# A change to a kernel

A Trainium2 kernel in raw Bass. Each change is traced through the code before it is run; then its result is given, and at the end why.

## The inputs

From the reference program:

~~~python
D_MODEL = 1024
BATCH = 1
SEQ = 1024
DEPTH = 1
CHUNK = 64
HEAD_DIM = 64
A_Q_HEADS = 8
A_KV_HEADS = 2
A_GROUP = A_Q_HEADS // A_KV_HEADS
A_WINDOW = 128
A_BAND = A_WINDOW // CHUNK
B_HEADS = 8
B_LEFT_CHUNKS = 8
B_BAND = B_LEFT_CHUNKS + 1
B_REL_CLIP = 256
T5_BUCKETS = 32
T5_MAX_DIST = 128
D_FF = 4 * D_MODEL
EPS = 1e-6
SCALE = HEAD_DIM ** -0.5
NEG = -1e30
A_Q_W = A_Q_HEADS * HEAD_DIM
A_KV_W = A_KV_HEADS * HEAD_DIM
B_W = B_HEADS * HEAD_DIM
MIX_W = A_Q_W + B_W
IN_W = A_Q_W + 2 * A_KV_W + 3 * B_W
kernel_name = "hybrid_swa_sink_chunked_relbias_block"
_drawn_inputs = setup_inputs
def setup_inputs(seed: int = 0) -> dict:
    key = jax.random.key(seed)
    ks = jax.random.split(key, 14)
    f32 = jnp.float32
    nrm = lambda k, shp, sc: jax.random.normal(k, shp, f32) * sc
    return {
        "x": nrm(ks[0], (BATCH, SEQ, D_MODEL), 1.0),
        "w_in": nrm(ks[1], (DEPTH, D_MODEL, IN_W), D_MODEL ** -0.5),
        "b_in": nrm(ks[2], (DEPTH, IN_W), 0.02),
        "w_out": nrm(ks[3], (DEPTH, MIX_W, D_MODEL), MIX_W ** -0.5),
        "sinks": nrm(ks[4], (DEPTH, A_Q_HEADS), 0.5),
        "t5_bias": nrm(ks[5], (T5_BUCKETS, A_Q_HEADS), 0.2),
        "rel_table": nrm(ks[6], (DEPTH, 2 * B_REL_CLIP + 1, B_HEADS), 0.2),
        "g_pre_mix": 1.0 + nrm(ks[7], (DEPTH, D_MODEL), 0.05),
        "g_post_mix": 1.0 + nrm(ks[8], (DEPTH, D_MODEL), 0.05),
        "g_pre_mlp": 1.0 + nrm(ks[9], (DEPTH, D_MODEL), 0.05),
        "g_post_mlp": 1.0 + nrm(ks[10], (DEPTH, D_MODEL), 0.05),
        "w_up": nrm(ks[11], (DEPTH, D_MODEL, D_FF), D_MODEL ** -0.5),
        "w_down": nrm(ks[12], (DEPTH, D_FF, D_MODEL), D_FF ** -0.5),
    }
def setup_inputs(seed=0):
    import zlib
    import numpy as np
    out = dict(_drawn_inputs(seed))
    spreads = {}
    factors = {'sinks': 8.0}
    for name, (base, spread) in spreads.items():
        noise = np.random.default_rng([zlib.crc32(name.encode()), seed]).standard_normal(out[name].shape)
        drawn = base * np.exp(spread * noise) if base else spread * noise
        out[name] = __import__('jax').numpy.asarray(drawn.astype(out[name].dtype))
    for name, factor in factors.items():
        out[name] = (out[name] * factor).astype(out[name].dtype)
    return out
~~~

## The kernel

This version passes the check below. Parts that the changes do not touch are left out, as marked.

~~~python
import math
from contextlib import ExitStack
import numpy as np
import concourse.bass as bass
from concourse import mybir
P = 128
D = 1024
SEQ = 1024
T = SEQ // P
KT = D // P
HD = 64
FF = 4 * D
EPS = 1e-6
# ... lines 14 to 16 left out
AK, AV, BV, BQ, BK = 4, 5, 6, 10, 14
FC = 256
NCH = FF // FC
HALF = SEQ // 2
KH = KT // 2
ORDER = (0, 4, 1, 5, 2, 3, 6, 7)
STEADY = (1, 2, 6, 7, 5, 4, 3)
# ... lines 24 to 33 stand in the diff
UNITS = 2 * T
WO_UNITS = (4, 5, 6, 7, 10, 11, 12, 13)
# ... lines 36 to 41 left out
def weights_at(c, p):
    return 7 * (c // 2) + WEIGHTS.index(p) + 1
# ... lines 44 to 53 left out
def build(nc, x, w_in, b_in, w_out, sinks, t5, rel, g_pre_mix, g_post_mix, g_pre_mlp, g_post_mlp,
# ... lines 55 to 59 left out
    def sem(name):
        return ctx.enter_context(nc.semaphore(name))
    with ctx:
# ... lines 63 to 87 left out
        def unit(name, u, shape, dt=F32):
            return sb(name, 2 * u, shape, dt)
        b1_hi = unit("b1_hi", 32, [P, KT, HALF], F32R)
        b1_lo = unit("b1_lo", 40, [P, KT, HALF], F32R)
        xr = sb("xr", 128, [P, 2, D])
        hs = sb("hs", 136, [P, 2, D])
        mixr_hi = sb("mixr_hi", 144, [P, 2, KT, P], F32R)
        mixr_lo = sb("mixr_lo", 152, [P, 2, KT, P], F32R)
        gy = sb("gy", 200, [P, D])
        raw = unit("raw", 88, [P, 2, KT, P])
        b_raw, b_lo = ({p: unit(f"{n}{p}", u, [P, KH, HALF], dt) for p, u in ((3, 48), (5, 52), (6, 56), (7, 60), (4, 84))}
                       for n, dt in (("b_raw", F32), ("b_lo", F32R)))
        b_hi = {p: unit(f"b_hi{p}", u, [P, KH, HALF], F32R) for p, u in ((3, 92), (5, 0), (6, 4), (7, 8), (4, 88))}
        up_raw = [unit("up_raw0", 80, [P, KT, FC]), unit("up_raw1", 96, [P, KT, FC])]
# ... lines 102 to 106 left out
        stage = [unit(f"stage{m}", 64 + m, [P, HALF]) for m in range(8)]
        A11, A12, A22, S1, S2, S3, S4, A21 = stage
# ... lines 109 to 112 left out
        sm_hi, sm_lo, tm_hi, tm_lo = ([unit(f"{n}{r}", ring_units[r][i], [P, HALF], F32R) for r in range(RING)]
                                  for i, n in enumerate(("sm_hi", "sm_lo", "tm_hi", "tm_lo")))
        sm_raw, tm_raw = ([unit(f"{n}{r}", ring_units[r][i], [P, HALF]) for r in range(RING)]
                        for i, n in ((1, "sm_raw"), (3, "tm_raw")))
        w11_units = (82, 83, 96, 97, 98, 99, 0, 1, 2, 3, 4, 5, 6, 7, 8, 9)
        w21_units = (10, 11, 12, 13, 14, 15, 30, 31, 48, 49, 50, 51, 52, 53, 54, 55)
        w22_units = (56, 57, 58, 59, 60, 61, 62, 63, 72, 73, 74, 75, 76, 77, 78, 79)
        w12_units = (64, 65, 66, 67, 68, 69, 70, 71, 84, 85, 86, 87, 88, 89, 90, 91)
# ... lines 121 to 127 stand in the diff
        small = sb("small", 207, [P, 160])
        bcol = small[:, 0:18]
        g1 = small[:, 18:26]
        g2 = small[:, 26:34]
        sink = small[:, 34:42]
        ss1, std1, var1, ya1, rs1 = (small[:, 42 + 8 * n:50 + 8 * n] for n in range(5))
# ... lines 134 to 136 left out
        ss2, std2, var2, ya2, rs2 = (small[:, 92 + 4 * n:96 + 4 * n] for n in range(5))
# ... lines 138 to 141 left out
        ps = ctx.enter_context(nc.psum_tensor("ps", [P, 8, 512], F32))
        def two(b):
            return ps[:, b:b + 2, :].rearrange("p b n -> p (b n)")
# ... lines 145 to 201 left out
        ssb, vb = small[:, 116:120], small[:, 120:124]
# ... lines 203 to 207 left out
        s_y = sem("y_ready")
        s_ssq = sem("sumsq2_ready")
        s_std2 = sem("std2_ready")
        s_ch2 = sem("rstd2_step")
        s_yn = sem("y_normed")
        s_x1 = sem("x1_ready")
        s_x1st = [sem(f"x1_stored{n}") for n in range(2)]
        s_h = sem("h2_rows_ready")
        s_t2 = sem("h2_transposed")
# ... lines 217 to 219 left out
        s_b22 = sem("b22_copied")
        s_tt1 = sem("t1_columns_formed")
# ... lines 222 to 224 left out
        s_blo = {p: sem(f"b_lo{p}_ready") for p in (3, 5, 6, 7, 4)}
        s_up = [sem(f"up_landed{n}") for n in range(2)]
        s_wsum = sem("up_weight_sums_ready")
        s_whi = [sem(f"up_hi_ready{n}") for n in range(2)]
        s_wlo = [sem(f"up_lo_ready{n}") for n in range(2)]
        s_prod = sem("up_products_made")
        s_p1s = sem("p1_copied")
        s_u2 = sem("u2_combined")
        s_u3 = sem("u3_combined")
        s_u4 = sem("u4_combined")
        s_c = {m: sem(f"c{m}_combined") for m in (11, 12, 21, 22)}
        s_u = {m: sem(f"u{m}_squared") for m in (11, 12, 21, 22)}
        s_usum = sem("u_sums_ready")
        s_ust = [sem(f"u_matrix{m}_stored") for m in range(7)]
        s_sl = [sem(f"s_landed{r}") for r in range(RING)]
        s_w11 = [sem(f"w11_landed{r}") for r in range(3)]
        s_wl = [sem(f"down_weights_landed{r}") for r in range(RING)]
        s_shi = sem("s_hi_ready")
        s_slo = sem("s_lo_ready")
        s_tsum = sem("down_weight_sums_ready")
# ... lines 245 to 250 stand in the diff
        s_yg = sem("y_scaled")
        s_ssf = sem("sumsq3_ready")
        s_ssh = sem("sumsq3_of_d1_ready")
# ... lines 254 to 261 stand in the diff
        s_out = sem("out_stored")
# ... lines 263 to 270 stand in the diff
            nc.vector.tensor_scalar(var, ss, 1.0 / D, EPS, ALU.mult, ALU.add).then_inc(chain, 1)
            nc.vector.reciprocal(ya, std).then_inc(chain, 1)
            dve.wait_ge(chain, done + 2)
            nc.vector.tensor_tensor(rs, ya, ya, ALU.mult).then_inc(chain, 1)
            dve.wait_ge(chain, done + 3)
            nc.vector.tensor_tensor(rs, rs, var, ALU.mult).then_inc(chain, 1)
# ... lines 277 to 280 left out
        STEP = 6
        block = ctx.enter_context(nc.Block())
        @block.sync
        def _(sp):
# ... lines 285 to 363 left out
            for pos in range(T):
                s, t = pos % 2, ORDER[pos]
                if pos == T - 2:
                    sp.wait_ge(s_mh, T)
                    sp.wait_ge(s_ml, T)
                    sp.dma_start(up_raw[1][:], w_up[1]).then_inc(s_up[1], 16)
                sp.wait_ge(s_x1, pos + 1)
                sp.dma_start(x1_dram[t * P:(t + 1) * P, :], xr[:, s]).then_inc(s_x1st[s], 16)
                if pos + 2 < T:
                    t = ORDER[pos + 2]
                    sp.wait_ge(s_x1st[s], 16 * (pos // 2 + 1))
# ... lines 375 to 387 stand in the diff
                    for r in range(RING):
                        sp.wait_ge(s_ust[0], 16 * (r + 1))
                        sp.dma_start(sm_raw[r][:], u_dram[0, r]).then_inc(s_sl[r], 16)
# ... lines 391 to 426 stand in the diff
            for t in range(T):
                if t < 4:
                    sp.wait_ge(s_o, t + 1)
                else:
                    sp.wait_ge(s_olast, t - 3)
                sp.dma_start(out[t * P:(t + 1) * P, :], xf[t][:]).then_inc(s_out, 16)
            sp.wait_ge(s_out, 16 * T)
        @block.gpsimd
        def _(pool):
# ... lines 436 to 493 left out
            pool.wait_ge(s_y, T)
            weight_sums(1)
            for c in range(2, NCH):
                u_sums(c - 2)
# ... lines 498 to 525 stand in the diff
            for b in range(4):
                pool.wait_ge(s_ssf, 5 + b)
                nc.gpsimd.tensor_tensor(y[:, 4 + b, 0:HALF], y[:, 4 + b, 0:HALF], gf[:, 0:HALF], ALU.mult).then_inc(s_yg, 1)
        @block.scalar
        def _(act):
# ... lines 531 to 640 left out
            def group0_hi(pos):
# ... lines 642 to 645 left out
                for k in range(KT):
                    nc.scalar.activation(raw[:, j % 2, k], two(4)[:, k * P:(k + 1) * P], ACT.Copy, scale=g2[:, k:k + 1]
                                         ).then_inc(s_raw, 1)
                act.wait_ge(s_raw, KT * (j + 1))
                nc.scalar.activation(b1_hi[:, :, j * P:(j + 1) * P], raw[:, j % 2], ACT.Copy).then_inc(s_b1hi, 1)
            def group1_b22(pos):
# ... lines 652 to 658 stand in the diff
                if ORDER[pos] < 4:
                    group0_hi(pos)
                else:
                    group1_b22(pos)
            def b_hi_part(p, part):
                cols = (slice(0, 256), slice(256, 512), slice(0, 512))[part]
                tiles = (2, 4, 4)[part]
                if p == 3:
                    act.wait_ge(s_b22, tiles)
                elif p == 5:
                    act.wait_ge(s_tt1, tiles)
                elif p == 6:
                    act.wait_ge(s_ts2, tiles)
                else:
                    act.wait_ge(s_ts, 2 * tiles)
                nc.scalar.activation(b_hi[p][:, :, cols], b_raw[p][:, :, cols], ACT.Copy).then_inc(s_bhi[p], 1)
            def w_hi(c, ps_):
                s = c % 2
                w = up_raw[s]
                for p in ps_:
                    if p in (1, 2, 4):
                        act.wait_ge(s_up[s], 16 * (c // 2 + 1))
                        src = {1: w[:, 0:KH, 0:P], 2: w[:, KH:KT, 0:P], 4: w[:, KH:KT, P:FC]}[p]
                    else:
                        act.wait_ge(s_wsum, 4 * c + {5: 1, 6: 2, 7: 3, 3: 4}[p])
                        src = wc_raw[s][p][:]
                    if c >= 2 and p == 1:
                        act.wait_ge(s_prod, chunk_made(c - 2))
                    nc.scalar.activation(wc_hi[s][p][:], src, ACT.Copy).then_inc(s_whi[s], 1)
            def out_norm(pos, between, before_h):
                s = pos % 2
                act.wait_ge(s_y, pos + 1)
                nc.scalar.activation(two(6), two(2 * s), ACT.Square, accum_out=ss2[:, s:s + 1]).then_inc(s_ssq, 1)
                act.wait_ge(s_ssq, 2 * pos + 1)
                nc.scalar.activation(std2[:, s:s + 1], ss2[:, s:s + 1], ACT.Sqrt, bias=epsc, scale=1.0 / D
                                     ).then_inc(s_std2, 1)
                between()
                act.wait_ge(s_x1, pos + 1)
                nc.scalar.activation(two(6), xr[:, s], ACT.Square, accum_out=ss2[:, 2 + s:3 + s]).then_inc(s_ssq, 1)
                act.wait_ge(s_ssq, 2 * pos + 2)
                nc.scalar.activation(std2[:, 2 + s:3 + s], ss2[:, 2 + s:3 + s], ACT.Sqrt, bias=epsc, scale=1.0 / D
                                     ).then_inc(s_std2, 1)
                before_h()
                act.wait_ge(s_ch2, STEP * (2 * pos + 2))
                nc.scalar.activation(hs[:, s], xr[:, s], ACT.Copy, scale=rs2[:, 2 + s:3 + s]).then_inc(s_h, 1)
# ... lines 704 to 714 left out
            for pos in range(T - 2):
                out_norm(pos, lambda: next_tiles(pos), nothing)
            def first_weights():
                transposed(T - 3)
                act.wait_ge(s_wofree, 1)
                w_hi(0, (1, 2))
# ... lines 721 to 742 stand in the diff
                    act.wait_ge(s_c[11], c)
# ... lines 744 to 776 stand in the diff
                act.wait_ge(s_ssf, 5 + b)
                nc.scalar.activation(std1[:, 4 + b:5 + b], ss1[:, 4 + b:5 + b], ACT.Sqrt, bias=vb[:, b:b + 1], scale=1.0 / D
                                     ).then_inc(s_stdf, 1)
            for n in range(STEPS2):
                q, c, r = n // NCH, n % NCH, n % RING
                act.wait_ge(s_sl[r], 16 * (n // RING + 1))
# ... lines 783 to 806 stand in the diff
        @block.vector
        def _(dve):
            nc.vector.memset(epsc, EPS).then_inc(s_ch1, 1)
# ... lines 810 to 926 left out
            def transposed(pos):
                g, j = group(pos)
                cols = slice(j * P, (j + 1) * P)
                if g == 0:
                    dve.wait_ge(s_b1hi, j + 1)
                    nc.vector.tensor_tensor(b1_lo[:, :, cols], raw[:, j % 2], b1_hi[:, :, cols].bitcast(F32), ALU.subtract
                                            ).then_inc(s_b1lo, 1)
                    return
                dve.wait_ge(s_t2, pos + 1)
# ... lines 936 to 942 stand in the diff
                dve.wait_ge(s_b22, j + 1)
                nc.vector.tensor_tensor(b_raw[6][:, :, cols], b_raw[3][:, :, cols], b_raw[5][:, :, cols], ALU.subtract
                                        ).then_inc(s_ts2, 1)
                dve.wait_ge(s_ts2, j + 1)
                nc.vector.tensor_tensor(b_raw[7][:, :, cols], b_raw[6][:, :, cols], raw[:, j % 2, 0:KH], ALU.subtract
# ... lines 948 to 950 left out
            def b_lo_part(p, part):
                cols = (slice(0, 256), slice(256, 512), slice(0, 512))[part]
                dve.wait_ge(s_bhi[p], (1, 2, 1)[part])
                if p in (3, 5):
                    dve.wait_ge(s_ts2, (2, 4, 4)[part])
                elif p == 6:
                    dve.wait_ge(s_ts, (4, 8, 8)[part])
                nc.vector.tensor_tensor(b_lo[p][:, :, cols], b_raw[p][:, :, cols], b_hi[p][:, :, cols].bitcast(F32),
                                        ALU.subtract).then_inc(s_blo[p], 1)
            def w_lo(c, ps_):
                s = c % 2
                w = up_raw[s]
                for p in ps_:
                    src = {1: w[:, 0:KH, 0:P], 2: w[:, KH:KT, 0:P], 4: w[:, KH:KT, P:FC]}[p] if p in (1, 2, 4) else wc_raw[s][p][:]
                    dve.wait_ge(s_whi[s], weights_at(c, p))
                    if p in (5, 6):
                        dve.wait_ge(s_wsum, 4 * c + {5: 2, 6: 4}[p])
                    nc.vector.tensor_tensor(wc_lo[s][p][:], src, wc_hi[s][p][:].bitcast(F32), ALU.subtract
                                            ).then_inc(s_wlo[s], 1)
# ... lines 970 to 986 stand in the diff
                     rs2[:, two_])
            def nothing():
# ... lines 989 to 998 left out
            for pos in range(T - 1):
# ... lines 1000 to 1021 stand in the diff
                    dve.wait_ge(s_usum, 4 * (c - 1) + {11: 3, 12: 3, 21: 4, 22: 1}[m])
                    if m != 12:
                        dve.wait_ge(s_ust[{11: 0, 21: 1, 22: 2}[m]], 16 * c)
                if m == 11:
                    dve.wait_ge(s_p1s, c + 1)
# ... lines 1027 to 1043 left out
            def sum_u2(c):
                dve.wait_ge(s_p1s, c + 1)
                dve.wait_ge(s_prod, MADE[c, 6])
                if c >= 1:
                    dve.wait_ge(s_u3, c)
                    dve.wait_ge(s_u4, c)
                nc.vector.tensor_tensor(u2[:], up_bank(c, 6), p1s[:], ALU.add).then_inc(s_u2, 1)
            def sum_u3(c):
                dve.wait_ge(s_u2, c + 1)
                dve.wait_ge(s_prod, MADE[c, 7])
                if c >= 1:
                    dve.wait_ge(s_c[22], c)
                    dve.wait_ge(s_c[21], c)
                nc.vector.tensor_tensor(u3[:], up_bank(c, 7), u2[:], ALU.add).then_inc(s_u3, 1)
            def sum_u4(c):
                dve.wait_ge(s_u2, c + 1)
                dve.wait_ge(s_prod, MADE[c, 5])
# ... lines 1061 to 1067 stand in the diff
            combine(0, 11)
            sum_u2(0)
# ... lines 1070 to 1080 stand in the diff
            sum_u4(1)
# ... lines 1082 to 1119 stand in the diff
                done = STEP * (b + 1)
                dve.wait_ge(s_stdf, 2 + b)
                nc.vector.scalar_tensor_tensor(out=var, in0=ss, scalar=1.0 / D, in1=vb[:, b:b + 1], op0=ALU.mult, op1=ALU.add
                                               ).then_inc(s_chf, 1)
                nc.vector.reciprocal(ya, std).then_inc(s_chf, 1)
                dve.wait_ge(s_chf, done + 2)
# ... lines 1126 to 1128 left out
                dve.wait_ge(s_chf, done + 4)
                nc.vector.tensor_scalar(rs, rs, -0.5, 1.5, ALU.mult, ALU.add).then_inc(s_chf, 1)
                dve.wait_ge(s_chf, done + 5)
                nc.vector.tensor_tensor(rs, rs, ya, ALU.mult).then_inc(s_chf, 1)
                dve.wait_ge(s_chf, done + 6)
                dve.wait_ge(s_ygh, 4)
# ... lines 1135 to 1172 stand in the diff
        @block.tensor
        def _(pe):
            def three(out, w_hi_, w_lo_, x_hi_, x_lo_, start, stop):
                pe.matmul(out, w_hi_, x_hi_, start=start, stop=False)
                pe.matmul(out, w_hi_, x_lo_, start=False, stop=False)
                return pe.matmul(out, w_lo_, x_hi_, start=False, stop=stop)
# ... lines 1179 to 1306 left out
            def out_tile(pos, low_first=False, between=None):
# ... lines 1308 to 1312 left out
                if low_first:
# ... lines 1314 to 1319 left out
                    for blk in range(2):
                        for k in range(KT):
# ... lines 1322 to 1324 left out
                            last = pe.matmul(ps[:, 2 * s + blk, :], mixr_lo[:, s, k], wo_hi[:, k, cols],
                                             start=False, stop=(k == KT - 1))
                else:
                    for blk in range(2):
                        cols = slice(blk * 512, blk * 512 + 512)
                        for k in range(KT):
                            last = three(ps[:, 2 * s + blk, :], mixr_hi[:, s, k], mixr_lo[:, s, k],
                                         wo_hi[:, k, cols], wo_lo[:, k, cols], k == 0, k == KT - 1)
                last.then_inc(s_y, 1)
            def h_transposes(pos):
# ... lines 1335 to 1347 stand in the diff
                out_tile(pos)
                if pos >= 2:
                    h_transposes(pos - 2)
            out_tile(T - 1, low_first=True, between=lambda: h_transposes(T - 3))
            def product(c, p):
# ... lines 1353 to 1372 left out
                for k in range(KH):
# ... lines 1374 to 1377 left out
                    last = three(up_bank(c, p), wc_hi[s][p][:, k], wc_lo[s][p][:, k], *moving, k == 0, k == KH - 1)
                last.then_inc(s_prod, 1)
            pe.wait_ge(s_b1lo, 4)
            pe.wait_ge(s_yn, T - 1)
            product(0, 1)
            h_transposes(T - 2)
            product(0, 2)
            pe.wait_ge(s_yn, T)
# ... lines 1386 to 1414 stand in the diff
            for b in range(4):
                for n in range(STEPS2 - RING, STEPS2):
                    last = down_step(n, (b,), False, n == STEPS2 - 1)
                last.then_inc(s_dn, 1)
def kernel(x, w_in, b_in, w_out, sinks, t5_bias, rel_table, g_pre_mix, g_post_mix, g_pre_mlp, g_post_mlp,
           w_up, w_down):
# ... lines 1421 to 1441 left out
        "w_up": tiles(a(w_up)[0], P, FC),
# ... lines 1443 to 1454 left out
~~~

## The check

Each version is built for the chip and then run in the instruction-level simulator with its race detector on. The run must end, and the outputs must be finite and agree with the reference within bounds. A version can fail by a data race, a semaphore race, a deadlock, NaN or inf, wrong values, a read of memory that it has not written, or a refusal by the build. The simulator fills memory that was never written with NaN and refuses most reads of bytes that still belong to an earlier tile.

## Change 1, to the kernel above

~~~diff
--- before.py
+++ after.py
@@ -24,10 +24,12 @@
 SEQUENCE = [(0, 1), (0, 2), (1, 1), (1, 2), (0, 5), (0, 6), (1, 5), (0, 7), (0, 4), (0, 3), (1, 6), (1, 7), (1, 4), (1, 3)
             ] + [(c, p) for c in range(2, NCH) for p in STEADY]
 MADE = {cp: n + 1 for n, cp in enumerate(SEQUENCE)}
-WEIGHTS = (1, 2, 4, 5, 6, 7, 3)
-DOWN = (1, 2, 3, 7, 5, 6, 4)
+WEIGHTS = (1, 2, 5, 6, 7, 4, 3)
+DOWN = (1, 2, 3, 5, 6, 7, 4)
 STORED = {1: 0, 2: 1, 4: 2, 5: 3, 6: 4, 7: 5, 3: 6}
 STEPS2 = 7 * NCH
+DOWN_LOADS = [(0, c) for c in range(NCH)] + [(k, c) for c in range(NCH) for k in (2, 1)]
+LOADED = {kc: n for n, kc in enumerate(DOWN_LOADS)}
 RING = 4
 A_KEYS, B_KEYS = 2, 5
 LA, LB = 384, 768
@@ -121,7 +123,7 @@
         w11, w21, w22, w12 = ([unit(f"{n}_{c}", u, [P, HALF]) for c, u in enumerate(us)]
                               for n, us in (("w11", w11_units), ("w21", w21_units), ("w22", w22_units), ("w12", w12_units)))
         y = unit("y", 32, [P, T, D])
-        xf = [unit(f"xf{t}", u, [P, D]) for t, u in enumerate((82, 96, 98, 0, 2, 4, 6, 8))]
+        xf = [unit(f"xf{t}", u, [P, D]) for t, u in enumerate((56, 58, 60, 62, 72, 74, 76, 78))]
         gf = unit("gf", 92, [P, D])
         dump = unit("dump", 94, [P, D])
         ident = sb("ident", 206.5, [P, P])
@@ -245,6 +247,7 @@
         s_thi = sem("t_hi_ready")
         s_tlo = sem("t_lo_ready")
         s_dn = sem("down_steps_made")
+        s_ycp = sem("down_products_copied")
         s_yev = sem("down_products_added")
         s_gf = sem("gf_landed")
         s_xf = sem("xf_landed")
@@ -254,8 +257,7 @@
         s_vb = sem("var3_of_d1_ready")
         s_stdf = sem("std3_ready")
         s_chf = sem("rstd3_step")
-        s_yr = sem("group0_y_scaled")
-        s_ogf = sem("group0_y_times_g")
+        s_yg0 = sem("group0_y_times_g")
         s_ygh = sem("group1_d1_times_g")
         s_o = sem("group0_out_ready")
         s_olast = sem("group1_out_ready")
@@ -263,8 +265,13 @@
         u_dram = nc.dram_tensor("u_matrices", (7, NCH, P, HALF), F32).ap()
         def mix_rows(g):
             return mix.rearrange("p (q g) k n -> p g q k n", g=2)[:, g]
+        def turned(pos):
+            return two(6 if pos == T - 1 else 4)
         def up_bank(c, p):
             return ps[:, (MADE[c, p] - 1) % 8, :]
+        down_weights = (w11, w21, w22, w12, w12, w11, w21)
+        def down_bank(q, b):
+            return ps[:, 4 * (q % 2) + b, :]
         def group(pos):
             return ORDER[pos] // 4, ORDER[pos] % 4
         def rstd(dve, chain, done, ss, std, var, ya, rs):
@@ -375,13 +382,6 @@
                     sp.wait_ge(s_h, pos + 1)
                     sp.dma_start(xr[:, s], x[t * P:(t + 1) * P, :]).then_inc(s_xr[s], 16)
             for c in range(NCH):
-                if c >= 1:
-                    for m in (3, 4, 5, 6):
-                        sp.wait_ge(s_usum, 4 * (c - 1) + m - 2)
-                        sp.dma_start(u_dram[m, c - 1], stage[m][:]).then_inc(s_ust[m], 16)
-                if c + 2 < NCH:
-                    sp.wait_ge(s_wlo[c % 2], weights_at(c, 3))
-                    sp.dma_start(up_raw[c % 2][:], w_up[c + 2]).then_inc(s_up[c % 2], 16)
                 if c == NCH - 1:
                     sp.wait_ge(s_prod, chunk_made(c - 1))
                     sp.wait_ge(s_wlo[1], weights_at(NCH - 1, 3))
@@ -391,36 +391,56 @@
                         sp.dma_start(w11[r][:], w_down[r, :, 0, 0:HALF]).then_inc(s_w11[0], 16)
                     for r in (4, 5):
                         sp.dma_start(w11[r][:], w_down[r, :, 0, 0:HALF]).then_inc(s_w11[0], 16)
+                if c >= 1:
+                    for m in (3, 4, 5, 6):
+                        sp.wait_ge(s_usum, 4 * (c - 1) + m - 2)
+                        sp.dma_start(u_dram[m, c - 1], stage[m][:]).then_inc(s_ust[m], 16)
+                if c + 2 < NCH:
+                    sp.wait_ge(s_wlo[c % 2], weights_at(c, 3))
+                    sp.dma_start(up_raw[c % 2][:], w_up[c + 2]).then_inc(s_up[c % 2], 16)
                 sp.wait_ge(s_u[11], c + 1)
                 sp.dma_start(u_dram[0, c], A11[:]).then_inc(s_ust[0], 16)
                 sp.wait_ge(s_u[22], c + 1)
                 sp.dma_start(u_dram[2, c], A22[:]).then_inc(s_ust[2], 16)
-                sp.wait_ge(s_u[21], c + 1)
-                sp.dma_start(u_dram[1, c], A12[:]).then_inc(s_ust[1], 16)
+                if c < NCH - 1:
+                    sp.wait_ge(s_u[21], c + 1)
+                    sp.dma_start(u_dram[1, c], A12[:]).then_inc(s_ust[1], 16)
+            def load_down_weights(i):
+                kind, c = DOWN_LOADS[i]
+                if i >= RING:
+                    sp.wait_ge(s_wl[i % RING], 16 * (i // RING))
+                if (kind, c) == (1, 0):
+                    for m in (2, 0, 1, 3, 4, 5, 6):
+                        sp.wait_ge(s_ust[m], 16 * NCH)
+                src = (w_down[c, :, 1, 0:HALF], w_down[c, :, 0, HALF:D], w_down[c, :, 1, HALF:D])[kind]
+                sp.dma_start((w21, w12, w22)[kind][c][:], src).then_inc(s_wl[i % RING], 16)
             sp.wait_ge(s_prod, len(SEQUENCE))
-            for c in range(6, NCH):
-                sp.dma_start(w11[c][:], w_down[c, :, 0, 0:HALF]).then_inc(s_w11[1 if c < 10 else 2], 16)
-            for m in (3, 4, 5, 6):
-                sp.wait_ge(s_usum, 4 * (NCH - 1) + m - 2)
-                sp.dma_start(u_dram[m, NCH - 1], stage[m][:]).then_inc(s_ust[m], 16)
+            for c in range(6, 10):
+                sp.dma_start(w11[c][:], w_down[c, :, 0, 0:HALF]).then_inc(s_w11[1], 16)
+            loaded = 0
             for n in range(RING, STEPS2):
                 q, c = n // NCH, n % NCH
                 m = STORED[DOWN[q]]
                 sp.wait_ge(s_ust[m], 16 * (c + 1))
                 sp.wait_ge(s_dn, n - RING + 1)
                 sp.dma_start(sm_raw[n % RING][:], u_dram[m, c]).then_inc(s_sl[n % RING], 16)
-                if n < RING + 3 * NCH:
-                    c, r = (n - RING) % NCH, (n - RING) // NCH
-                    if r == 2 and c == 0:
-                        for i in (2, 3, 4, 5, 6, 0, 1):
-                            sp.wait_ge(s_ust[i], 16 * NCH)
-                    src = (w_down[c, :, 1, 0:HALF], w_down[c, :, 1, HALF:D], w_down[c, :, 0, HALF:D])[r]
-                    if n >= 2 * RING:
-                        sp.wait_ge(s_wl[n % RING], 16 * (n // RING - 1))
-                    sp.dma_start((w21, w22, w12)[r][c][:], src).then_inc(s_wl[n % RING], 16)
+                if n == RING:
+                    for c in range(10, NCH):
+                        sp.dma_start(w11[c][:], w_down[c, :, 0, 0:HALF]).then_inc(s_w11[2], 16)
+                    sp.wait_ge(s_u[21], NCH)
+                    sp.dma_start(u_dram[1, NCH - 1], A12[:]).then_inc(s_ust[1], 16)
+                if n == RING + 3:
+                    for m in (3, 4, 5, 6):
+                        sp.wait_ge(s_usum, 4 * (NCH - 1) + m - 2)
+                        sp.dma_start(u_dram[m, NCH - 1], stage[m][:]).then_inc(s_ust[m], 16)
+                if n > RING + 3:
+                    for _ in range(1 + n % 2):
+                        if loaded < len(DOWN_LOADS):
+                            load_down_weights(loaded)
+                            loaded += 1
                 if n == 4 * NCH:
                     sp.dma_start(gf[:], bass.AP(g_post_mlp.tensor, 0, [[0, P], [1, D]])).then_inc(s_gf, 16)
-                if n == 5 * NCH + 4:
+                if n == 4 * NCH + 4:
                     sp.wait_ge(s_tsum, 2 * NCH)
                     for t in range(T):
                         sp.dma_start(xf[t][:], x1_dram[t * P:(t + 1) * P, :]).then_inc(s_xf, 16)
@@ -498,28 +518,7 @@
                 weight_sums(c)
             u_sums(NCH - 2)
             u_sums(NCH - 1)
-            for n in range(3 * NCH, STEPS2):
-                q, c = n // NCH, n % NCH
-                if q == 3:
-                    pool.wait_ge(s_wl[c % RING], 16 * ((2 * NCH + c) // RING + 1))
-                    pool.wait_ge(s_dn, n - RING + 1)
-                    nc.gpsimd.tensor_tensor(tm_raw[n % RING][:], w22[c][:], w12[c][:], ALU.subtract).then_inc(s_tsum, 1)
-                elif q == 4:
-                    pool.wait_ge(s_tsum, n - 3 * NCH - NCH + 1)
-                    nc.gpsimd.tensor_tensor(w12[c][:], w12[c][:], w11[c][:], ALU.subtract).then_inc(s_tsum, 1)
-                elif q == 5:
-                    pool.wait_ge(s_tlo, n - NCH + 1)
-                    nc.gpsimd.tensor_tensor(w12[c][:], w22[c][:], w12[c][:], ALU.subtract).then_inc(s_tsum, 1)
-                else:
-                    pool.wait_ge(s_tlo, n - NCH + 1)
-                    nc.gpsimd.tensor_tensor(w12[c][:], w12[c][:], w21[c][:], ALU.subtract).then_inc(s_tsum, 1)
             pool.wait_ge(s_gf, 16)
-            pool.wait_ge(s_xf, 16 * T)
-            for t in range(4):
-                pool.wait_ge(s_yr, t + 1)
-                nc.gpsimd.tensor_tensor(y[:, t], y[:, t], gf[:], ALU.mult).then_inc(s_ogf, 1)
-                pool.wait_ge(s_ogf, t + 1)
-                nc.gpsimd.tensor_tensor(xf[t][:], xf[t][:], y[:, t], ALU.add).then_inc(s_o, 1)
             for b in range(4):
                 pool.wait_ge(s_ssh, b + 1)
                 nc.gpsimd.tensor_tensor(y[:, 4 + b, HALF:D], y[:, 4 + b, HALF:D], gf[:, HALF:D], ALU.mult).then_inc(s_ygh, 1)
@@ -652,7 +651,7 @@
                 j = ORDER[pos] - 4
                 act.wait_ge(s_t2, pos + 1)
                 for k in range(KH):
-                    last = nc.scalar.activation(b_raw[3][:, k, j * P:(j + 1) * P], two(4)[:, (KH + k) * P:(KH + k + 1) * P],
+                    last = nc.scalar.activation(b_raw[3][:, k, j * P:(j + 1) * P], turned(pos)[:, (KH + k) * P:(KH + k + 1) * P],
                                                 ACT.Copy, scale=g2[:, KH + k:KH + k + 1])
                 last.then_inc(s_b22, 1)
             def transposed(pos):
@@ -721,22 +720,22 @@
             def last_between():
                 act.wait_ge(s_y, T)
                 w_hi(1, (1, 2))
-                b_hi_part(5, 0)
             def last_before_h():
                 transposed(T - 2)
-                b_hi_part(6, 0)
-                b_hi_part(7, 0)
             out_norm(T - 2, lambda: next_tiles(T - 2), first_weights)
             out_norm(T - 1, last_between, last_before_h)
-            b_hi_part(3, 0)
-            w_hi(0, (4, 5, 6))
+            b_hi_part(5, 0)
+            w_hi(0, (5,))
             transposed(T - 1)
             b_hi_part(5, 1)
-            b_hi_part(6, 1)
-            b_hi_part(7, 1)
-            b_hi_part(3, 1)
-            w_hi(0, (7, 3))
+            b_hi_part(6, 2)
+            w_hi(0, (6,))
+            b_hi_part(7, 2)
+            w_hi(1, (5,))
+            w_hi(0, (7, 4))
             b_hi_part(4, 2)
+            b_hi_part(3, 2)
+            w_hi(0, (3,))
             def copy_p1(c):
                 act.wait_ge(s_prod, MADE[c, 1])
                 if c >= 1:
@@ -744,33 +743,29 @@
                     act.wait_ge(s_u2, c)
                 nc.scalar.activation(p1s[:], up_bank(c, 1), ACT.Copy).then_inc(s_p1s, 1)
             copy_p1(0)
-            w_hi(1, (4, 5))
+            w_hi(1, (6, 7, 4, 3))
             copy_p1(1)
-            w_hi(1, (6, 7, 3))
-            w_hi(2, (1, 2, 4, 5, 6, 7, 3))
+            w_hi(2, WEIGHTS)
             for c in range(2, NCH):
                 copy_p1(c)
                 if c + 1 < NCH:
-                    w_hi(c + 1, (1, 2, 4, 5, 6, 7, 3))
+                    w_hi(c + 1, WEIGHTS)
             def square_group0(t):
-                act.wait_ge(s_yev, 41 + t)
+                act.wait_ge(s_yev, 13 + t)
                 if t:
                     act.wait_ge(s_ssf, t)
                 nc.scalar.activation(dump[:], y[:, t], ACT.Square, accum_out=ss1[:, t:t + 1]).then_inc(s_ssf, 1)
             def root_group0():
                 act.wait_ge(s_ssf, 4)
                 nc.scalar.activation(std1[:, 0:4], ss1[:, 0:4], ACT.Sqrt, bias=epsc, scale=1.0 / D).then_inc(s_stdf, 1)
-            def scale_group0(t):
-                act.wait_ge(s_chf, STEP)
-                nc.scalar.activation(y[:, t], y[:, t], ACT.Copy, scale=rs1[:, t:t + 1]).then_inc(s_yr, 1)
             def square_d1(b):
-                act.wait_ge(s_yev, 49 + b)
+                act.wait_ge(s_yev, 21 + b)
                 if b:
                     act.wait_ge(s_ssh, b)
                 nc.scalar.activation(dump[:, 0:HALF], y[:, 4 + b, HALF:D], ACT.Square, accum_out=ssb[:, b:b + 1]
                                      ).then_inc(s_ssh, 1)
             def last_root(b):
-                act.wait_ge(s_yev, 53 + b)
+                act.wait_ge(s_yev, 25 + b)
                 act.wait_ge(s_ssf, 4 + b)
                 nc.scalar.activation(dump[:, 0:HALF], y[:, 4 + b, 0:HALF], ACT.Square, accum_out=ss1[:, 4 + b:5 + b]
                                      ).then_inc(s_ssf, 1)
@@ -783,24 +778,29 @@
                 if n >= RING:
                     act.wait_ge(s_dn, n - RING + 1)
                 nc.scalar.activation(sm_hi[r][:], sm_raw[r][:], ACT.Copy).then_inc(s_shi, 1)
-                if q < 3:
-                    if q == 0:
-                        act.wait_ge(s_w11[(c >= 6) + (c >= 10)], 16 * (6, 4, 6)[(c >= 6) + (c >= 10)])
-                    else:
-                        act.wait_ge(s_wl[c % RING], 16 * (((q - 1) * NCH + c) // RING + 1))
-                    src = (w11, w21, w22)[q][c]
+                if q == 0:
+                    act.wait_ge(s_w11[(c >= 6) + (c >= 10)], 16 * (6, 4, 6)[(c >= 6) + (c >= 10)])
+                elif q < 3:
+                    i = LOADED[2 * (q - 1), c]
+                    act.wait_ge(s_wl[i % RING], 16 * (i // RING + 1))
                 else:
                     act.wait_ge(s_tsum, n - 3 * NCH + 1)
-                    src = tm_raw[r] if q == 3 else w12[c]
-                nc.scalar.activation(tm_hi[r][:], src[:], ACT.Copy).then_inc(s_thi, 1)
-                if q == 6 and 1 <= c < 5:
-                    square_group0(c - 1)
-                elif q == 6 and c == 5:
+                nc.scalar.activation(tm_hi[r][:], down_weights[q][c][:], ACT.Copy).then_inc(s_thi, 1)
+                if c < 4 and q in (1, 3, 4):
+                    act.wait_ge(s_dn, NCH * q)
+                    if q == 1:
+                        dst = y[:, 4 + c, 0:HALF]
+                    elif q == 3:
+                        dst = y[:, c, HALF:D]
+                    else:
+                        dst = y[:, 4 + c, HALF:D]
+                    nc.scalar.activation(dst, down_bank(q - 1, c), ACT.Copy).then_inc(s_ycp, 1)
+                if q == 5 and 8 <= c < 12:
+                    square_group0(c - 8)
+                elif q == 5 and c == 12:
                     root_group0()
-                elif q == 6 and 7 <= c < 11:
-                    scale_group0(c - 7)
-                elif q == 6 and 11 <= c < 15:
-                    square_d1(c - 11)
+                elif q == 6 and 8 <= c < 12:
+                    square_d1(c - 8)
             act.wait_ge(s_vb, 1)
             for b in range(4):
                 last_root(b)
@@ -936,7 +936,7 @@
                 dve.wait_ge(s_raw, KT * (j + 1))
                 for k in range(KH):
                     last = nc.vector.scalar_tensor_tensor(
-                        out=b_raw[5][:, k, cols], in0=two(4)[:, k * P:(k + 1) * P], scalar=g2[:, k:k + 1],
+                        out=b_raw[5][:, k, cols], in0=turned(pos)[:, k * P:(k + 1) * P], scalar=g2[:, k:k + 1],
                         in1=raw[:, j % 2, k], op0=ALU.mult, op1=ALU.subtract)
                 last.then_inc(s_tt1, 1)
                 dve.wait_ge(s_tt1, j + 1)
@@ -970,17 +970,18 @@
             def out_norm(pos, between, before_rstd):
                 s = pos % 2
                 one, two_ = slice(s, s + 1), slice(2 + s, 3 + s)
+                if pos >= 2:
+                    dve.wait_ge(s_t2, pos - 1)
+                dve.wait_ge(s_y, pos + 1)
+                nc.vector.tensor_tensor(hs[:, s], two(2 * s), gy[:], ALU.mult).then_inc(s_yn, 1)
+                between()
                 dve.wait_ge(s_std2, 2 * pos + 1)
                 rstd(dve, s_ch2, 2 * STEP * pos, ss2[:, one], std2[:, one], var2[:, one], ya2[:, one], rs2[:, one])
                 dve.wait_ge(s_ch2, 2 * STEP * pos + STEP)
-                if pos >= 2:
-                    dve.wait_ge(s_t2, pos - 1)
-                nc.vector.scalar_tensor_tensor(out=hs[:, s], in0=two(2 * s), scalar=rs2[:, one], in1=gy[:],
-                                               op0=ALU.mult, op1=ALU.mult).then_inc(s_yn, 1)
-                between()
                 dve.wait_ge(s_yn, pos + 1)
                 dve.wait_ge(s_xr[s], 16 * (pos // 2 + 1))
-                nc.vector.tensor_tensor(xr[:, s], xr[:, s], hs[:, s], ALU.add).then_inc(s_x1, 1)
+                nc.vector.scalar_tensor_tensor(out=xr[:, s], in0=hs[:, s], scalar=rs2[:, one], in1=xr[:, s],
+                                               op0=ALU.mult, op1=ALU.add).then_inc(s_x1, 1)
                 before_rstd()
                 dve.wait_ge(s_std2, 2 * pos + 2)
                 rstd(dve, s_ch2, 2 * STEP * pos + STEP, ss2[:, two_], std2[:, two_], var2[:, two_], ya2[:, two_],
@@ -1000,22 +1001,20 @@
                 out_norm(pos, lambda: next_mix(pos), lambda: next_columns(pos))
             transposed(T - 3)
             w_lo(0, (1, 2))
-            def last_before_rstd():
-                w_lo(1, (1, 2))
-                transposed(T - 2)
-            out_norm(T - 1, nothing, last_before_rstd)
+            out_norm(T - 1, nothing, lambda: w_lo(1, (1, 2)))
+            transposed(T - 2)
             b_lo_part(5, 0)
-            b_lo_part(6, 0)
-            b_lo_part(7, 0)
-            b_lo_part(3, 0)
-            w_lo(0, (4, 5, 6))
+            w_lo(0, (5,))
             transposed(T - 1)
             b_lo_part(5, 1)
-            b_lo_part(6, 1)
-            b_lo_part(7, 1)
-            b_lo_part(3, 1)
-            w_lo(0, (7, 3))
+            b_lo_part(6, 2)
+            w_lo(0, (6,))
+            b_lo_part(7, 2)
+            w_lo(1, (5,))
+            w_lo(0, (7, 4))
             b_lo_part(4, 2)
+            b_lo_part(3, 2)
+            w_lo(0, (3,))
             def combine(c, m):
                 dst = {11: A11, 12: A21, 21: A12, 22: A22}[m]
                 if c >= 1:
@@ -1061,7 +1060,6 @@
                 if c >= 1:
                     dve.wait_ge(s_usum, 4 * (c - 1) + 3)
                 nc.vector.tensor_tensor(A21[:], up_bank(c, 5), u2[:], ALU.add).then_inc(s_u4, 1)
-            w_lo(1, (4, 5))
             for s in range(2):
                 dve.wait_ge(s_x1st[s], 16 * (T // 2))
             dve.wait_ge(s_t2, T)
@@ -1070,11 +1068,11 @@
             sum_u4(0)
             sum_u3(0)
             combine(0, 22)
-            w_lo(1, (6, 7, 3))
+            w_lo(1, (6, 7, 4, 3))
             combine(0, 21)
             combine(0, 12)
             combine(1, 11)
-            w_lo(2, (1, 2, 4))
+            w_lo(2, (1, 2))
             sum_u2(1)
             sum_u3(1)
             combine(1, 22)
@@ -1082,38 +1080,58 @@
             w_lo(2, (5, 6, 7))
             combine(1, 21)
             combine(1, 12)
-            w_lo(2, (3,))
-            for c in range(2, NCH):
-                nxt = c + 1 < NCH
-                if nxt:
-                    w_lo(c + 1, (1, 2, 4))
+            w_lo(2, (4, 3))
+            for c in range(2, NCH - 1):
+                w_lo(c + 1, (1, 2))
                 combine(c, 11)
-                if nxt:
-                    w_lo(c + 1, (5,))
+                w_lo(c + 1, (5,))
                 sum_u2(c)
-                if nxt:
-                    w_lo(c + 1, (6,))
+                w_lo(c + 1, (6,))
                 sum_u3(c)
-                if nxt:
-                    w_lo(c + 1, (7,))
+                w_lo(c + 1, (7,))
                 combine(c, 22)
                 sum_u4(c)
-                if nxt:
-                    w_lo(c + 1, (3,))
+                w_lo(c + 1, (4, 3))
                 combine(c, 21)
                 combine(c, 12)
-            def quarter(m, b):
-                g, d = divmod({11: 0, 12: 1, 21: 2, 22: 3}[m], 2)
-                return y[:, 4 * g + b, d * HALF:(d + 1) * HALF]
-            def add_product(q, m, b):
-                bank = ps[:, 4 * (q % 2) + b, :]
-                dst = quarter(m, b)
-                if q == 0:
-                    nc.vector.tensor_copy(dst, bank).then_inc(s_yev, 1)
-                elif DOWN[q] == 4:
-                    nc.vector.tensor_tensor(dst, dst, bank, ALU.subtract).then_inc(s_yev, 1)
+            def add_product(q, b, last=False):
+                bank = down_bank(q - 1, b)
+                u = y[:, 4 + b, 0:HALF]
+                if q == 2:
+                    dve.wait_ge(s_ycp, b + 1)
+                    nc.vector.tensor_tensor(y[:, b, 0:HALF], bank, u, ALU.add).then_inc(s_yev, 1)
+                elif q == 4:
+                    dve.wait_ge(s_ycp, 5 + b)
+                    nc.vector.tensor_tensor(y[:, b, HALF:D], bank, y[:, b, HALF:D], ALU.add).then_inc(s_yev, 1)
+                elif q == 7:
+                    nc.vector.tensor_tensor(u, u, bank, ALU.subtract).then_inc(s_yev, 1)
+                elif not last:
+                    nc.vector.tensor_tensor(u, bank, u, ALU.add).then_inc(s_yev, 1)
+                elif q == 5:
+                    dve.wait_ge(s_yev, 9 + b)
+                    nc.vector.tensor_tensor(y[:, b, HALF:D], u, y[:, b, HALF:D], ALU.add).then_inc(s_yev, 1)
                 else:
-                    nc.vector.tensor_tensor(dst, bank, dst, ALU.add).then_inc(s_yev, 1)
+                    dve.wait_ge(s_yev, 17 + b)
+                    dve.wait_ge(s_ycp, 9 + b)
+                    nc.vector.tensor_tensor(y[:, 4 + b, HALF:D], u, y[:, 4 + b, HALF:D], ALU.add).then_inc(s_yev, 1)
+            def next_weights(q, c):
+                if q == 2:
+                    i = LOADED[1, c]
+                    dve.wait_ge(s_wl[i % RING], 16 * (i // RING + 1))
+                    nc.vector.tensor_tensor(w12[c][:], w12[c][:], w11[c][:], ALU.subtract).then_inc(s_tsum, 1)
+                elif q == 3:
+                    nc.vector.tensor_tensor(w12[c][:], w22[c][:], w12[c][:], ALU.subtract).then_inc(s_tsum, 1)
+                elif q == 4:
+                    nc.vector.tensor_tensor(w11[c][:], w12[c][:], w11[c][:], ALU.subtract).then_inc(s_tsum, 1)
+                elif q == 5:
+                    nc.vector.tensor_tensor(w21[c][:], w12[c][:], w21[c][:], ALU.subtract).then_inc(s_tsum, 1)
+            def low_parts(n):
+                q, c, r = n // NCH, n % NCH, n % RING
+                dve.wait_ge(s_shi, n + 1)
+                nc.vector.tensor_tensor(sm_lo[r][:], sm_raw[r][:], sm_hi[r][:].bitcast(F32), ALU.subtract).then_inc(s_slo, 1)
+                dve.wait_ge(s_thi, n + 1)
+                nc.vector.tensor_tensor(tm_lo[r][:], down_weights[q][c][:], tm_hi[r][:].bitcast(F32), ALU.subtract
+                                        ).then_inc(s_tlo, 1)
             def normalise(b):
                 cols = slice(4 + b, 5 + b)
                 ss, std, var, ya, rs = (v[:, cols] for v in (ss1, std1, var1, ya1, rs1))
@@ -1135,38 +1153,48 @@
                 dve.wait_ge(s_yg, b + 1)
                 nc.vector.scalar_tensor_tensor(out=xf[4 + b][:], in0=y[:, 4 + b], scalar=rs, in1=xf[4 + b][:],
                                                op0=ALU.mult, op1=ALU.add).then_inc(s_olast, 1)
-            added = 0
-            for n in range(STEPS2):
-                q, c, r = n // NCH, n % NCH, n % RING
-                dve.wait_ge(s_shi, n + 1)
-                nc.vector.tensor_tensor(sm_lo[r][:], sm_raw[r][:], sm_hi[r][:].bitcast(F32), ALU.subtract).then_inc(s_slo, 1)
-                dve.wait_ge(s_thi, n + 1)
-                if q < 3:
-                    src = (w11, w21, w22)[q][c]
-                else:
-                    src = tm_raw[r] if q == 3 else w12[c]
-                nc.vector.tensor_tensor(tm_lo[r][:], src[:], tm_hi[r][:].bitcast(F32), ALU.subtract).then_inc(s_tlo, 1)
-                if q >= 1:
-                    quarters = {1: (11, 12, 21, 22), 2: (11,), 3: (12,), 7: (21, 22), 5: (12, 22), 6: (12, 21, 22)}[DOWN[q - 1]]
-                    if c < 4 * len(quarters):
-                        if c == 0:
-                            dve.wait_ge(s_dn, NCH * q)
-                        if added >= 4:
-                            dve.wait_ge(s_yev, added - 3)
-                        add_product(q - 1, quarters[c // 4], c % 4)
-                        added += 1
-                if q == 6 and c == 6:
+            combine(NCH - 1, 11)
+            sum_u2(NCH - 1)
+            low_parts(0)
+            sum_u3(NCH - 1)
+            low_parts(1)
+            combine(NCH - 1, 22)
+            sum_u4(NCH - 1)
+            low_parts(2)
+            combine(NCH - 1, 21)
+            low_parts(3)
+            combine(NCH - 1, 12)
+            for n in range(4, STEPS2):
+                q, c = n // NCH, n % NCH
+                low_parts(n)
+                if c < 4 and q in (2, 4, 5, 6):
+                    dve.wait_ge(s_dn, NCH * q)
+                    add_product(q, c)
+                elif 4 <= c < 8 and q in (5, 6):
+                    add_product(q, c - 4, last=True)
+                if 2 <= q <= 5:
+                    dve.wait_ge(s_tlo, n + 1)
+                    next_weights(q, c)
+                if q == 5 and c == 15:
                     dve.wait_ge(s_stdf, 1)
                     rstd(dve, s_chf, 0, ss1[:, 0:4], std1[:, 0:4], var1[:, 0:4], ya1[:, 0:4], rs1[:, 0:4])
-                elif q == 6 and c == 15:
-                    dve.wait_ge(s_ssh, 4)
-                    nc.vector.tensor_scalar(vb, ssb, 1.0 / D, EPS, ALU.mult, ALU.add).then_inc(s_vb, 1)
-            dve.wait_ge(s_xf, 16 * T)
-            dve.wait_ge(s_yev, 48)
+                    dve.wait_ge(s_gf, 16)
+                    dve.wait_ge(s_xf, 16 * T)
+                elif q == 6 and 8 <= c < 12:
+                    nc.vector.tensor_tensor(y[:, c - 8], y[:, c - 8], gf[:], ALU.mult).then_inc(s_yg0, 1)
+                elif q == 6 and c >= 12:
+                    t = c - 12
+                    dve.wait_ge(s_chf, STEP)
+                    dve.wait_ge(s_yg0, t + 1)
+                    nc.vector.scalar_tensor_tensor(out=xf[t][:], in0=y[:, t], scalar=rs1[:, t:t + 1], in1=xf[t][:],
+                                                   op0=ALU.mult, op1=ALU.add).then_inc(s_o, 1)
+                    if c == 14:
+                        dve.wait_ge(s_ssh, 4)
+                        nc.vector.tensor_scalar(vb, ssb, 1.0 / D, EPS, ALU.mult, ALU.add).then_inc(s_vb, 1)
             dve.wait_ge(s_vb, 1)
             for b in range(4):
                 dve.wait_ge(s_dn, STEPS2 - 3 + b)
-                add_product(6, 21, b)
+                add_product(7, b)
                 if b >= 1:
                     normalise(b - 1)
             normalise(3)
@@ -1335,13 +1363,15 @@
                 pe.wait_ge(s_h, pos + 1)
                 raws = sum(ORDER[i] < 4 for i in range(pos))
                 b22s = pos - raws
+                if pos == T - 1:
+                    raws = b22s = 0
                 if raws:
                     pe.wait_ge(s_raw, KT * raws)
                 if b22s:
                     pe.wait_ge(s_b22, b22s)
                     pe.wait_ge(s_tt1, b22s)
                 for k in range(KT):
-                    last = pe.transpose(two(4)[:, k * P:(k + 1) * P], hs[:, pos % 2, k * P:(k + 1) * P], ident[:])
+                    last = pe.transpose(turned(pos)[:, k * P:(k + 1) * P], hs[:, pos % 2, k * P:(k + 1) * P], ident[:])
                 last.then_inc(s_t2, 1)
             pe.wait_ge(s_wolo, KT)
             for pos in range(T - 1):
@@ -1386,29 +1416,38 @@
             product(1, 1)
             product(1, 2)
             h_transposes(T - 1)
-            pe.wait_ge(s_b22, 4)
-            pe.wait_ge(s_tt1, 4)
+            pe.wait_ge(s_b22, 3)
+            pe.wait_ge(s_tt1, 3)
             for c, p in SEQUENCE[4:]:
                 if c == 0:
-                    pe.wait_ge(s_blo[p], 1 if p == 4 else 2)
+                    pe.wait_ge(s_blo[p], 2 if p == 5 else 1)
                 if MADE[c, p] == 7:
-                    pe.wait_ge(s_ssq, 2 * T)
+                    pe.wait_ge(s_b22, 4)
+                    pe.wait_ge(s_tt1, 4)
                 product(c, p)
             def down_step(n, bs, first, final):
                 q, r = n // NCH, n % RING
                 for b in bs:
                     tok = slice(b * P, (b + 1) * P)
-                    last = three(ps[:, 4 * (q % 2) + b, :], sm_hi[r][:, tok], sm_lo[r][:, tok], tm_hi[r][:], tm_lo[r][:],
+                    last = three(down_bank(q, b), sm_hi[r][:, tok], sm_lo[r][:, tok], tm_hi[r][:], tm_lo[r][:],
                                  first, final)
                 return last
-            for m in (11, 12, 21, 22):
-                pe.wait_ge(s_c[m], NCH)
             for n in range(STEPS2 - RING):
                 q, c = n // NCH, n % NCH
                 pe.wait_ge(s_slo, n + 1)
                 pe.wait_ge(s_tlo, n + 1)
-                if c == 0 and q >= 2:
-                    pe.wait_ge(s_yev, 4 * (0, 4, 5, 6, 8, 10)[q - 1])
+                if n == 0:
+                    pe.wait_ge(s_c[12], NCH - 1)
+                    pe.wait_ge(s_p1s, NCH)
+                    pe.wait_ge(s_c[11], NCH)
+                    pe.wait_ge(s_u2, NCH)
+                elif n == NCH:
+                    for m in (21, 22, 12):
+                        pe.wait_ge(s_c[m], NCH)
+                elif c == 0 and q in (3, 5, 6):
+                    pe.wait_ge(s_yev, {3: 4, 5: 8, 6: 12}[q])
+                if c == 0 and q in (2, 4, 5):
+                    pe.wait_ge(s_ycp, {2: 4, 4: 8, 5: 12}[q])
                 down_step(n, range(4), c == 0, c == NCH - 1).then_inc(s_dn, 1)
             pe.wait_ge(s_slo, STEPS2)
             pe.wait_ge(s_tlo, STEPS2)
~~~

### Trace

Step 1. Hunks, in order.
- Constants: `WEIGHTS`, `DOWN`, new `DOWN_LOADS`, `LOADED`.
- Layout: `xf` moves to units 56-63 and 72-79. New `s_ycp`; `s_yg0` replaces `s_yr`/`s_ogf`. Helpers `turned`, `down_weights`, `down_bank`.
- SP: last-chunk prefetch moves ahead of the S stores; the last `s_u[21]` store is deferred; down loads are rescheduled.
- Pool: weight sums and group-0 output leave for DVE.
- ACT: new order of b/w high parts; PSUM copies into `y`; new `s_yev` counts.
- DVE: `out_norm` multiplies by gy before rstd; `add_product` is rewritten, `next_weights` and `low_parts` are new; the last chunk interleaves with low parts.
- PE: last transpose goes to banks 6-7; new waits at down phases.

Step 2. Weight algebra. `down_weights` gives w11, w21, w22, w12, w12, w11, w21 for products 1,2,3,5,6,7,4. `next_weights` forms w12-w11 at q=2 (T1), w22-w12 = B22-B12+B11 at q=3 (T2), w12-w11 = B22-B12 at q=4 (T3), and w12-w21 = T2-B21 at q=5 (T4). All four equal the removed Pool results. At n=48 ACT waits `n - 3*NCH + 1` = 1, at n=111 64; DVE's increment at step n-16 gives exactly those counts.

Step 3. Output algebra. ACT copies P1 into u=`y[:,4+b,0:HALF]` at q=1, P3 at q=3, P5 at q=4. DVE: q=2 P1+P2=C11; q=4 P3+P5; q=5 u=P1+P6=U2, then C12=U2+P3+P5; q=6 u=U3, then C22=U3+P5; q=7 u-P4=C21. Counts on `s_yev` are 4, 8, 12, 16, 20, 24, 28. The waits 9+b, 17+b, 13+t, 21+b and 25+b each name the right write.

Step 4. Are down banks reused early? q=2 over P1 waits `s_ycp` 4; q=3 over P2 waits `s_yev` 4; q=4 over P3 waits `s_ycp` 8; q=5 over P5 waits both `s_yev` 8 and `s_ycp` 12; q=6 over P6 waits `s_yev` 12. No overwrite is loose.

Step 5. Start of the down phase. Chunk 15 has MADE 106..112, banks 1..7 for P1,P2,P6,P7,P5,P4,P3; bank 0 holds (14,3). At n=0 the waits `s_c[12] >= 15`, `s_p1s`, `s_c[11]`, `s_u2` at 16 free banks 0-3. At n=16 `s_c` 21, 22, 12 free 4-7.

Step 6. Could interleaving block? PE n=0 needs c11 and u2, both ahead of `low_parts(0)`. SP at n=4 needs `s_dn` 1, then `s_u[21]` 16, whose combine precedes `low_parts(3)`. SP at n=7 needs `s_dn` 4, then the Pool sums after `combine(15,12)`. The prefetch at c=15 waits for `w_lo(15,(4,3))`, issued before `combine(14,21)` and needing no store from SP iteration 15. No cycle shows. The lines that define `ring_units` are left out.

Step 7. Down loads. SP issues one or two per n from n=8. i=0 (w21[0]) precedes its use at n=16; i=16 (w22[0]) goes out near n=18, for n=32; i=47 (w12[15]) near n=39, for n=47. w12 lies over the stages, and `(kind, c) == (1, 0)` waits all seven `s_ust` at 256, already issued by n=7. Each `s_wl` slot has one load in flight.

Step 8. `xf` over w22. SP waits `s_tsum` 32 at n=68; the q=3 subtraction is w22's last read and makes counts 17..32. DVE waits `s_gf` and `s_xf` 128 before use. These bytes are written first.

Step 9. Group-0 tail. DVE overwrites `y[:, c-8]` at q=6 after `s_stdf` 1, which follows four squares. `s_yg0` t+1 and `s_chf` 6 guard the fused add. `vb` at c=14 waits `s_ssh` 4, whose squares wait 21..24, made at c=4..7.

Step 10. Weight order. w_hi for c=0 runs 1,2 / 5 / 6 / 7,4 / 3; c=1 runs 1,2 / 5 / 6,7,4,3; DVE matches. `weights_at(c,3)` stays `7 * (c // 2) + 7`, so SP's reload guard holds. PE waits `s_blo` 2 only for p=5, split into two parts; the others use part 2 and make 1. The ACT and DVE lists agree, so none starves.

Step 11. Last transpose in banks 6-7. ACT's Square output there ends before `s_h` 8, which PE awaits. Product 7 (bank 6) waits `s_b22` and `s_tt1` 4. Product 5 (bank 4) waits 3 of each, which covers position 6. The removed `s_ssq` wait is thus covered.

Step 12. `out_norm`: `s_yn` no longer implies ACT's Square has read `two(2*s)`. Can PE overwrite? Product (0,1) needs `w_hi(0,(1,2))`, behind ACT's `s_ssq` wait for position 6; product (1,1) needs `w_hi(1,(1,2))` in `last_between`, behind position 7's. For `out_tile(pos+2)` the deciding waits are left out; `next_tiles(pos)` runs after the Square, but its body is not printed. The fused add waits `s_ch2` and `s_yn`, and (y*gy)*rs is the same value.

Step 13. ACT Square and DVE multiply now both read `two(2*s)` after `s_y` alone. Likewise at q=4 ACT copies and DVE adds from `down_bank(3, b)`, both after `s_dn` 64; DVE waits only `s_ycp` 5+b, while this copy raises 9+b. The Trainium skill's PSUM page says two engines on one bank and quadrant collide on hardware, reads included. As data accesses they are two reads with no write. Whether the simulator's detector counts them is not stated. This remains the open risk.

Step 14. Operands: each DVE op takes at most one PSUM input; ACT copies write fp32 to SBUF; `next_weights` operands are all SBUF from partition 0. They are legal.

Step 15. Counts, banks, algebra and waits agree throughout. The riskiest new access is the paired read of a bank by ACT and DVE; PE's overwrite of it is closed by `pe.wait_ge(s_ycp, {2: 4, 4: 8, 5: 12}[q])` together with `s_yev` 8. If a fault appears it would be B, from those paired reads or from the unprinted `out_tile` wait. The forecast is a pass.

Verdict before the run: it passes the check (chance of passing: 75 in 100).

### Result

The version failed with a data race.

~~~text
PsumBankConflict: PSUM bank conflict (core 0): Activation READ(ps) and the earlier DVE READ(ps) both use PSUM bank 0, partitions 0-31, and nothing orders them: the earlier instruction is DVE instruction #946 and engine Activation is only synchronized with DVE instructions through #944.
Prior Instruction I-4539 : DVE TensorTensor wait:S[y_ready]>=1 out=[dt.float32@hs_77_set:[[2048, 128], [1, 1024]]] in=[dt.float32@ps_set:[[4096, 128], [1, 1024]], dt.float32@gy_80_set:[[1024, 128], [1, 1024]]] op=AluOpType.mult  update:S[y_normed]++1
Current Instruction I-2374 : ACT Activation wait:S[y_ready]>=1 out=[dt.float32@ps_set+3072:[[4096, 128], [1, 1024]], dt.float32@small_246_set+92:[[160, 128], [1, 1]]] in=[dt.float32@ps_set:[[4096, 128], [1, 1024]], 0, 1, 0] func=ActivationFunctionType.Square  update:S[sumsq2_ready]++1
~~~

## Trying a fix

Step 13 found it: Activation's `Square` and DVE #946's multiply (`y_normed`) both read bank 0 after `y_ready` 1, with Activation synchronized only through #944. DVE must wait for the matching `s_ssq`; its q=4 add likewise needs `s_ycp` 9+b.

~~~diff
--- before.py
+++ after.py
@@ -974,4 +974,5 @@
                     dve.wait_ge(s_t2, pos - 1)
                 dve.wait_ge(s_y, pos + 1)
+                dve.wait_ge(s_ssq, 2 * pos + 1)
                 nc.vector.tensor_tensor(hs[:, s], two(2 * s), gy[:], ALU.mult).then_inc(s_yn, 1)
                 between()
@@ -1102,5 +1103,5 @@
                     nc.vector.tensor_tensor(y[:, b, 0:HALF], bank, u, ALU.add).then_inc(s_yev, 1)
                 elif q == 4:
-                    dve.wait_ge(s_ycp, 5 + b)
+                    dve.wait_ge(s_ycp, 9 + b)
                     nc.vector.tensor_tensor(y[:, b, HALF:D], bank, y[:, b, HALF:D], ALU.add).then_inc(s_yev, 1)
                 elif q == 7:
~~~

Each DVE read now follows the ACT read of its banks, and `s_yn` again implies that the Square has finished. The old code waited on `s_std2` at the first place, which is later than `s_ssq`, so no cycle arises there. At q=4 the ACT copy needs only `s_dn` 64 and earlier DVE work. The remaining risk is a second fault in the rescheduled down phase or in left-out lines such as `ring_units`. A pass is likelier than not. Chance of passing: 71 in 100.

The patched version passed the check.

The pass shows that with both waits in place the reported conflict is gone and no second fault appears; the `s_ssq` wait is the one that orders the reported pair; the patched version was not run on a chip. The q=4 line had no run of its own. The fault is cured, giving up only the overlap of the paired reads; the multiply still precedes rstd. "likewise needs" is too strong: at q=4, ACT waiting for `s_yev` 5 + c would also order the pair. "needs only" leaves out ACT's own `s_sl` wait at that step, which ACT has passed before DVE's `low_parts` of the same step can finish.

## Why change 1 failed

Before the change, `dve.wait_ge(s_std2, 2 * pos + 1)` stood ahead of DVE's bank read; that root waits for the `s_ssq` of the finished Square. The deciding rule stands in the message and the Trainium skill's "PSUM — Partial Sum Buffer": two engines may not access one bank and quadrant at once, reads included. Measured there, colliding reads mostly return wrong data, so on a chip these reads can return wrong data when they overlap.

The trace in hindsight. Step 13 found the very pair, and also the q=4 one: "both read `two(2*s)` after `s_y` alone". It then weakened the finding with "As data accesses they are two reads with no write" and "Whether the simulator's detector counts them is not stated".

The page that the step itself cited has read against read collide, and the printed waits showed that no semaphore orders the two. The wait `dve.wait_ge(s_std2, 2 * pos + 1)` is still there, but the bank read moved ahead of it; that move should have been listed with the protection it gave up.

Step 12 followed only PE's overwrite after `s_yn` lost its meaning, not the ACT read beside it. Step 15 then forecast a pass over a fault already traced, and its "waits agree throughout" was false.

The second pair in Step 13 stands unordered in the failing version; the patched version orders it with `dve.wait_ge(s_ycp, 9 + b)`. The bank counts of Step 4 and the `s_yev` counts of Step 3 hold.

To carry over. When a change moves a PSUM access ahead of a wait or adds a second engine to a bank, check that waits, directly or through a chain, order every two accesses by different engines to the same bank and quadrant, two reads included.
